# A change to a kernel

A Trainium2 kernel in raw Bass. Each change is traced through the code before it is run; then its result is given, and at the end why.

## The inputs

From the reference program:

~~~python
D_MODEL = 1024
BATCH = 1
SEQ = 1024
DEPTH = 1
DEC_BATCH = 8
DEC_SEQ = 4
PAST_LEN = 8192
PAGE_SIZE = 128
HGRN_KD = 128
HGRN_HEADS = D_MODEL // HGRN_KD
HGRN_VD = D_MODEL // HGRN_HEADS
HGRN_K = HGRN_HEADS * HGRN_KD
HGRN_V = HGRN_HEADS * HGRN_VD
CHUNK = 16
CONV_DIM = D_MODEL
CONV_WIDTH = 31
D_FF = -(-8 * D_MODEL // (3 * 256)) * 256
EPS = 1e-6
IN_SIZES = (HGRN_K, HGRN_K, HGRN_V, HGRN_V, CONV_DIM, CONV_DIM, D_MODEL, D_MODEL)
IN_COLS = sum(IN_SIZES)
IN_SPLITS = tuple(int(s) for s in np.cumsum(IN_SIZES)[:-1])
kernel_name = "hgrn2_conformer_gated_hybrid_step"
_drawn_inputs = setup_inputs
def setup_inputs(seed: int = 0) -> dict:
    key = jax.random.key(seed)
    ks = jax.random.split(key, 24)
    f32 = jnp.float32
    nrm = lambda k, shape, s: jax.random.normal(k, shape, f32) * s
    d = D_MODEL
    return {
        "x_prompt": nrm(ks[0], (BATCH, SEQ, d), 1.0),
        "x_sample": nrm(ks[1], (DEC_BATCH, DEC_SEQ, d), 1.0),
        "state_hgrn": nrm(ks[2], (DEPTH, DEC_BATCH, HGRN_HEADS, HGRN_KD, HGRN_VD), 0.5),
        "state_conv": nrm(ks[3], (DEPTH, DEC_BATCH, CONV_WIDTH - 1, CONV_DIM), 0.5),
        "c_prompt": nrm(ks[4], (BATCH, d), 1.0),
        "c_sample": nrm(ks[5], (DEC_BATCH, d), 1.0),
        "w_ada": nrm(ks[6], (DEPTH, d, 6 * d), 0.5 * d ** -0.5),
        "b_ada": nrm(ks[7], (DEPTH, 6 * d), 0.02),
        "norm_mix_w": 1.0 + nrm(ks[8], (DEPTH, d), 0.02),
        "w_in": nrm(ks[9], (DEPTH, d, IN_COLS), d ** -0.5),
        "b_in": nrm(ks[10], (DEPTH, IN_COLS), 0.02),
        "lb_logits": nrm(ks[11], (DEPTH + 1, HGRN_K), 1.0),
        "hgrn_norm_w": 1.0 + nrm(ks[12], (DEPTH, HGRN_V), 0.02),
        "conv_dw_w": nrm(ks[13], (DEPTH, CONV_WIDTH, CONV_DIM), CONV_WIDTH ** -0.5),
        "conv_dw_b": nrm(ks[14], (DEPTH, CONV_DIM), 0.02),
        "conv_ln_w": 1.0 + nrm(ks[15], (DEPTH, CONV_DIM), 0.02),
        "conv_ln_b": nrm(ks[16], (DEPTH, CONV_DIM), 0.02),
        "w_out": nrm(ks[17], (DEPTH, HGRN_V + CONV_DIM, d), (HGRN_V + CONV_DIM) ** -0.5),
        "norm_ffn_w": 1.0 + nrm(ks[18], (DEPTH, d), 0.02),
        "w_ffn_in": nrm(ks[19], (DEPTH, d, 2 * D_FF), d ** -0.5),
        "w_ffn_out": nrm(ks[20], (DEPTH, D_FF, d), D_FF ** -0.5),
        "norm_final_w": 1.0 + nrm(ks[21], (d,), 0.02),
    }
def setup_inputs(seed=0):
    import zlib
    import numpy as np
    out = dict(_drawn_inputs(seed))
    spreads = {}
    factors = {'norm_mix_w': 2.902,
     'hgrn_norm_w': 8.0,
     'conv_dw_b': 8.0,
     'conv_ln_w': 8.0,
     'conv_ln_b': 8.0,
     'norm_ffn_w': 8.0,
     'norm_final_w': 2.747}
    for name, (base, spread) in spreads.items():
        noise = np.random.default_rng([zlib.crc32(name.encode()), seed]).standard_normal(out[name].shape)
        drawn = base * np.exp(spread * noise) if base else spread * noise
        out[name] = __import__('jax').numpy.asarray(drawn.astype(out[name].dtype))
    for name, factor in factors.items():
        out[name] = (out[name] * factor).astype(out[name].dtype)
    return out
~~~

## The kernel

This version passes the check below. Parts that the changes do not touch are left out, as marked.

~~~python
from contextlib import ExitStack
import concourse.bass as bass
from concourse import mybir
F32, F32R, I32 = mybir.dt.float32, mybir.dt.float32r, mybir.dt.int32
ACT = mybir.ActivationFunctionType
ALU = mybir.AluOpType
ds = bass.ds
P = 128
D = 1024
NJ = D // P
TP = 1024
NS, LS = 8, 4
TS = NS * LS
T = TP + TS
# ... lines 15 to 24 left out
NSEQ = 1 + NS
# ... lines 26 to 28 left out
NT = len(ORDER)
# ... lines 30 to 44 left out
ADA_COL, BACK_COL = 384, 368
# ... lines 46 to 49 left out
LAST = ([("rec", n) for n in range(5)] + [("mu", n) for n in range(3)] + [("rec", n) for n in range(5, 20)]
        + [("lnss", 0)] + [("rec", 20)] + [("lnr", n) for n in range(3)]
        + [("rec", n) for n in range(21, NFILL)])
# ... lines 53 to 57 left out
ZT = NT * NJ
Z_OUT = ZT + NJ
# ... lines 60 to 68 left out
P0_C, P0_VEC, P0_X = 0, 1, 2
# ... lines 70 to 76 left out
class Idx:
    def __init__(self, n, i=None, per=0):
        assert per % 2 == 0
        self.n, self.i, self.per = n, i, per
    def __add__(self, m):
        return Idx(self.n + m, self.i, self.per)
    @property
    def v(self):
        return self.n if self.i is None else self.i * self.per + self.n
    @property
    def half(self):
        return self.n // 2 if self.i is None else self.i * (self.per // 2) + self.n // 2
    @property
    def par(self):
        return self.n % 2
# ... lines 92 to 117 left out
        self.eng, self.chain, self.n, self.last, self.met = eng, chain, 0, None, met
    def do(self, ins):
        ins.then_inc(self.chain, 1)
        self.n += 1
        self.last = (self.chain, self.n)
    def tell(self, ins, sem, value):
        ins.then_inc(sem, 1)
        self.last = (sem, value)
# ... lines 126 to 135 left out
        self.n, self.last = 0, None
def program(nc, x_prompt, x_sample, state_hgrn, state_conv, c_prompt, c_sample, w_ada, b_ada, norm_mix_w, w_in, b_in,
# ... lines 138 to 147 left out
    class Place:
        def __init__(self, start, end):
            self.p, self.end, self.where = start, end, {}
        def __call__(self, name, shape, dt=F32):
            n = 4
            for s in shape[1:]:
                n *= s
            self.where[name] = self.p
            t = at(name, shape, dt, self.p)
            self.p += (n + 31) // 32 * 32
            assert self.p <= self.end, (name, self.p, self.end)
            return t
    EIGHT = NJ * T * 4
# ... lines 161 to 167 stand in the diff
    m_lo = [at("m_lo_a", [P, NJ, T], F32R, A1), at("m_lo_b", [P, NJ, T], F32R, A2)]
    m_hi = [at("m_hi_a", [P, NJ, T], F32R, C1), at("m_hi_b", [P, NJ, T], F32R, B1)]
    x2 = at("x2", [P, NJ, T], F32, C2)
    h2_hi, h2_lo = at("h2_hi", [P, NJ, T], F32R, A1), at("h2_lo", [P, NJ, T], F32R, A2)
    act_hi, act_lo = at("act_hi", [P, NF, GW], F32R, B1), at("act_lo", [P, NF, GW], F32R, B1 + NF * GW * 4)
    h2buf = at("h2buf", [P, GW], F32, B1 + 2 * NF * GW * 4)
    ystage = at("ystage", [P, D], F32, B1 + (2 * NF + 1) * GW * 4)
    w_raw = [at(f"w_raw{i}", [P, 8, P], F32, WR + i * 4096) for i in range(2)]
    w_hi = [at(f"w_hi{i}", [P, 8, P], F32R, WR + (2 + i) * 4096) for i in range(2)]
    w_lo = [at(f"w_lo{i}", [P, 8, P], F32R, WR + (4 + i) * 4096) for i in range(2)]
    d = Place(DD, END)
    ta, tb = d("ta", [P, T]), d("tb", [P, T])
    tab = (ta, tb)
# ... lines 181 to 189 stand in the diff
    ms9, rs9 = d("ms9", [P, NC + 1]), d("rs9", [P, NC + 1])
    r = Place(C1, WR)
    att = r("att", [P, NC, P])
    vtok, ktok = r("vtok", [P, NC, P]), r("ktok", [P, NC, P])
    S, S0 = r("S", [P, NC, P]), r("S0", [P, NS, P])
    k, qd, f = (r(n, [P, T]) for n in ("k", "qd", "f"))
    sqs, k0s, k1s, q0s, q1s = (r(n, [P, TS]) for n in ("sqs", "k0s", "k1s", "q0s", "q1s"))
    assert r.p <= C2
    r.p = C2
    q, v = r("q", [P, T]), r("v", [P, T])
    tot = r("tot", [P, T])
    up, us = r("up", [P, UT]), r("us", [P, NS, US])
    O, gate, aw = r("O", [P, T]), r("gate", [P, T]), r("aw", [P, 8, P])
    tail = r("tail", [P, HIST + TS])
    att_s = r("att_s", [TS, TS])
    vtok_s, ktok_s = r("vtok_s", [TS, P]), r("ktok_s", [TS, P])
# ... lines 206 to 212 stand in the diff
    murow = at("murow", [P, T], F32, r.where["up"])
    e = Place(C1, WR)
    ada_w = [e(f"ada_w{i}", [P, 8, 2 * P]) for i in range(2)]
    xrow = [e(f"xrow{i}", [P, D]) for i in range(XBUF)]
    hrow = e("hrow", [NS // 2 * HIST, 2, D])
    ht = e("ht", [P, NJ, NS * HIST])
    crow, csig = e("crow", [NSEQ, D]), e("csig", [NSEQ, D])
    vrow = e("vrow", [P, 4, P])
    xsq = e("xsq", [P, T])
    hbuf = (ta, tb, xsq)
    Z = [ctx.enter_context(nc.psum_tensor(f"Z{i}", [P, G, 512], F32)) for i in range(2)]
    R = [ctx.enter_context(nc.psum_tensor(f"R{i}", [P, 512], F32)) for i in range(2)]
    def sem(name):
        return ctx.enter_context(nc.semaphore(name))
# ... lines 227 to 229 left out
    w_hi_ready, w_split = sem("w_hi_ready"), sem("w_split")
# ... lines 231 to 240 left out
    met = (const_ready, 2)
# ... lines 242 to 266 left out
    def zfree(tile):
        return z_free[tile.par], tile.half + 1
    def loaded(b):
        return w_loaded[b.par], (b.half + 1) * 16
    def z3(par):
        return Z[par][:, :, 0:GW]
# ... lines 273 to 293 left out
    def p0_bank(n):
        return Z[n // 3 % 2][:, n % 3, :]
    def rec7(n):
        return Idx(REC7 + LAST_AT[("rec", n)])
    with ctx:
        block = ctx.enter_context(nc.Block())
        @block.sync
        def _(sp):
            def load_block(b, src, n=8):
                wait_apart(sp, met, w_split, b.v if b.i is None and b.n < 2 else (b + (-1)).v)
                sp.dma_start(w_raw[b.par][:, 0:n, :], src).then_inc(w_loaded[b.par], 16)
            sp.dma_start(crow[0:1, :], c_prompt).then_inc(c_loaded, 16)
            sp.dma_start(crow[1:NSEQ, :], c_sample).then_inc(c_loaded, 16)
# ... lines 307 to 313 left out
            def load_ada_cols(n):
                if n >= 2:
                    sp.wait_ge(adaw_used, n - 1)
                sp.dma_start(ada_w[n % 2][:, :, :], wada_v[:, :, n * 2 * P:(n + 1) * 2 * P]) \
# ... lines 318 to 353 left out
            def load_ada(hh, p):
                sp.dma_start(aw[:, :, :], wada_v[:, :, ds(hh.v * P + (G1 + p) * D, P)]).then_inc(ada_loaded, 16)
# ... lines 356 to 399 left out
            def body(h, t0, f, rec):
                for j in range(NT):
                    load_block(t0 + j, win_v[:, :, ds(h.v * P + ORDER[j] * D, P)]) if not (
                        h.i is None and h.n == 0 and j < 2) else None
                    if j == 1:
# ... lines 405 to 407 left out
                        if not rec:
                            load_ada(h, 0)
                    early = h.i is None and h.n < 2
                    recurrence_io(j, h + (-1) if rec else None, f,
# ... lines 412 to 414 left out
            for j in range(NJ):
                load_block(Idx(ZT + j), win_v[:, :, SGB * D + j * P:SGB * D + (j + 1) * P])
# ... lines 417 to 423 left out
                if j >= 3:
                    sp.wait_ge(*zfree(Idx(ZT + j - 3)))
# ... lines 426 to 436 left out
            for b in range(2):
                load_block(Idx(Z_OUT + b), wout_v[:, b * 8:b * 8 + 8, 0:P])
                j = NJ - 3 + b
                sp.wait_ge(*zfree(Idx(ZT + j)))
# ... lines 441 to 451 left out
            sp.wait_ge(*zfree(Idx(ZT + j)))
# ... lines 453 to 458 left out
            def load_residual(j):
                wait(sp, x2_summed, (j + (-1)).v)
                sp.dma_start(tab[j.par][:, :], xt_dram[ds(j.v, 1), :, :].rearrange("o p t -> (o p) t")) \
                    .then_inc(xr_loaded[j.par], 16)
# ... lines 463 to 520 left out
        def _(pe):
            mm, transpose = nc.tensor.matmul, nc.tensor.transpose
            pe.wait_ge(const_ready, 2)
            def fill0(n):
                if n >= 6:
                    pe.wait_ge(p0_evac, n - 5)
                return p0_bank(n)
            pe.wait_ge(c_ready, 1)
            bank = fill0(P0_C)
            for j in range(NJ):
                last = transpose(bank[:, j * NSEQ:(j + 1) * NSEQ], crow[:, j * P:(j + 1) * P], ident[0:NSEQ, 0:NSEQ])
            last.then_inc(p0_done, 1)
            pe.wait_ge(rows_loaded, 16 * 12)
            bank, col = fill0(P0_VEC), 0
            for tile, n in enumerate((NVA, NVB, NDW // 2, NDW // 2)):
                last = transpose(bank[:, col:col + n], vrow[0:n, tile, :], ident[0:n, 0:n])
                col += n
            last.then_inc(p0_done, 1)
            def ada_cols(n):
                pe.wait_ge(adaw_loaded[n % 2], 16 * (n // 2 + 1))
# ... lines 541 to 547 stand in the diff
            for t in range(NC + 1):
                pe.wait_ge(x_loaded[t % XBUF], 16 * (t // XBUF + 1))
                m = P if t < NC else TS
                for hf in range(2):
                    bank = fill0(P0_X + 2 * t + hf)
                    for j in range(4):
                        last = transpose(bank[:, j * m:(j + 1) * m],
                                         xrow[t % XBUF][0:m, (4 * hf + j) * P:(4 * hf + j + 1) * P], ident[0:m, 0:m])
                    last.then_inc(p0_done, 1)
# ... lines 557 to 570 left out
            for j in range(2 * NJ):
                last = transpose(bank[:, j * NSEQ:(j + 1) * NSEQ],
                                 tab[j // NJ][0:NSEQ, j % NJ * P:(j % NJ + 1) * P], ident[0:NSEQ, 0:NSEQ])
            last.then_inc(p0_done, 1)
            pe.wait_ge(rms_ready, 1)
            for n, (t0, w) in enumerate(ROW_PARTS):
                bank = fill0(P0_ROWS + n)
                for c in range(0, w, P):
                    m = min(P, w - c)
                    last = mm(bank[:, c:c + m], rs9[0:m, (t0 + c) // P:(t0 + c) // P + 1].to_broadcast([m, P]),
                              ident[0:m, 0:m], start=True, stop=True)
                last.then_inc(p0_done, 1)
            def products(b, outs, n, hi, lo, first, last_block, at_slot=None, slots=(), before_row=None):
                whi, wlo = w_hi[b.par], w_lo[b.par]
                pe.wait_ge(w_split, b.v + 1)
                for kt in range(n):
                    if before_row is not None:
                        before_row(kt)
                    for m, (w, x) in enumerate(((whi, hi), (whi, lo), (wlo, hi))):
                        for g, out in enumerate(outs):
                            last = mm(out, w[:, kt, :], x(kt, g), start=first and kt == 0 and m == 0,
                                      stop=last_block and kt == n - 1 and m == 2)
                    if kt == n - 1:
                        last.then_inc(block_done, 1)
                    for s in range(slots.count(kt)):
                        at_slot()
            def z_tile(b, at_slot=None, slots=(), before_row=None):
# ... lines 598 to 602 left out
                products(b, [Z[t.par][:, g, 0:GW] for g in range(G)], NJ,
                         lambda kt, g: h_hi[:, kt, g * GW:(g + 1) * GW], lambda kt, g: h_lo[:, kt, g * GW:(g + 1) * GW],
                         True, True, at_slot, slots, before_row)
            def small(fill):
                if not (fill.i is None and fill.n < 2):
                    pe.wait_ge(fill_evac, (fill + (-1)).v)
                return R[fill.par]
            def tr(out, in_, m):
                return transpose(out, in_, ident[0:m, 0:m])
# ... lines 612 to 620 stand in the diff
                    m = min(P, w - c)
                    i = (t0 + c) // P
                    last = mm(bank[:, c:c + m], recips[0:m, i:i + 1].to_broadcast([m, P]), ident[0:m, 0:m],
                              start=True, stop=True)
                return last
            def rec_fill(n, hh, fill, of):
                def ready(m):
                    pe.wait_ge(operands_ready, hh.v * NREADY + m)
                def read(m):
                    pe.wait_ge(fill_evac, of(m).v + 1)
                bank = small(fill)
                if n in (N_VT0, N_VT1):
                    if n == N_VT0:
                        pe.wait_ge(*zfree(Idx(NT * hh.n + ORDER.index(SV), hh.i, NT * hh.per)))
                    for c in range(4):
                        cc = c + 4 * (n - N_VT0)
                        last = tr(bank[:, c * P:(c + 1) * P], v[:, cc * P:(cc + 1) * P], P)
                elif n == N_MISC:
                    pe.wait_ge(u_ready, hh.v + 1)
                    tr(bank[0:TS, 0:P], v[:, TP:T], P)
                    last = tr(bank[0:HIST + TS, P:2 * P], tail[:, :], P)
                elif n in (N_DG0, N_DG1):
                    ready(R_START)
                    for c in range(4):
                        cc = (c + 4 * (n - N_DG0)) * P
                        last = mm(bank[:, c * P:(c + 1) * P], k[:, cc:cc + P], q[:, cc:cc + P], start=True, stop=True)
                elif N_LV <= n < N_LV + LV:
                    lv = n - N_LV
                    ready(R_START if lv == 0 else R_LEVEL + lv - 1)
                    for c in range(NC):
                        last = mm(bank[:, c * HB:(c + 1) * HB], k[:, c * P:(c + 1) * P],
                                  halves(qd[:, c * P:(c + 1) * P], 1 << lv, 1), start=True, stop=True)
                elif n == N_SATT:
                    ready(R_LEVEL + 1)
                    mm(bank[0:TS, 0:TS], k0s[:, :], q[:, TP:T], start=True, stop=True)
                    mm(bank[0:TS, TS:2 * TS], k0s[:, :], q0s[:, :], start=True, stop=True)
                    last = mm(bank[0:TS, 2 * TS:3 * TS], k1s[:, :], q1s[:, :], start=True, stop=True)
                elif n in (N_KT0, N_KT1):
                    ready(R_LEVEL + LV - 1)
                    for c in range(4):
                        cc = c + 4 * (n - N_KT0)
                        last = tr(bank[:, c * P:(c + 1) * P], k[:, cc * P:(cc + 1) * P], P)
                elif n == N_KTS:
                    last = tr(bank[0:TS, 0:P], k[:, TP:T], P)
                elif n in (N_KV0, N_KV1):
                    read(N_KT0 + n - N_KV0)
                    for c in range(4):
                        cc = c + 4 * (n - N_KV0)
                        last = mm(bank[:, c * P:(c + 1) * P], ktok[:, cc, :], vtok[:, cc, :], start=True, stop=True)
                elif n in (N_O0, N_O1):
                    read(N_KV0 + n - N_O0)
                    for c in range(4):
                        cc = c + 4 * (n - N_O0)
                        out = bank[:, c * P:(c + 1) * P]
                        last = mm(out, vtok[:, cc, :], att[:, cc, :], start=True, stop=cc == 0)
                        if cc:
                            last = mm(out, S[:, cc - 1, :], qd[:, cc * P:(cc + 1) * P], start=False, stop=True)
                elif n == N_OS:
                    pe.wait_ge(s0_loaded, (hh.v + 1) * 16)
                    mm(bank[:, 0:TS], vtok_s[:, :], att_s[:, :], start=True, stop=False)
                    for s in range(NS):
                        last = mm(bank[:, s * LS:(s + 1) * LS], S0[:, s, :], qd[:, TP + s * LS:TP + (s + 1) * LS],
                                  start=False, stop=s == NS - 1)
                elif n in (N_KVS0, N_KVS1):
                    hf = 0 if n == N_KVS0 else 1
                    ready(R_VBLK)
                    last = mm(bank[:, :], ktok_s[:, :], vblk[:, 4 * hf:4 * hf + 4, :], start=True, stop=True)
                elif n == N_SS:
                    pe.wait_ge(square_ready, hh.v + 1)
                    for c in range(NC):
                        mm(bank[:, c:c + 1], sqp[:, c * P:(c + 1) * P], ones[:, :], start=True, stop=True)
                    last = mm(bank[0:TS, NC:NC + 1], sqs[:, :], ones[:, :], start=True, stop=True)
                else:
                    if n == N_R0:
# ... lines 695 to 701 stand in the diff
            def token_sums(bank, row, n):
                for c in range(0, n, P):
                    m = min(P, n - c)
                    last = mm(bank[0:m, c // P:c // P + 1], row[:, c:c + m], ones[:, :], start=True, stop=True)
                return last
            def body(h, t0, f, rec):
                at = [0]
                def slot():
                    n = fill_in_slot(at[0])
                    if rec and n is not None:
                        rec_fill(n, h + (-1), f + n, lambda m: f + m)
                    at[0] += 1
                for j in range(NT):
                    first = h.i is None and h.n == 0 and j == 0
                    z_tile(t0 + j, slot, (1, 3, 5, 7), (lambda kt: pe.wait_ge(h_ready, kt + 1)) if first else None)
            heads(pe, body, lambda: None)
            at = [0]
            def last_slot():
# ... lines 720 to 725 left out
                if kind == "rec":
# ... lines 727 to 729 left out
                if kind == "mu":
# ... lines 731 to 733 left out
                    last = mm(bank[:, 0:w], ones[:, :].to_broadcast([P, P]), ysum[:, t0:t0 + w], start=True, stop=True)
# ... lines 735 to 742 left out
            for j in range(NJ):
                z_tile(Idx(ZT + j), last_slot, LAST_AFTER)
            def out_tile(ft):
                t = Idx(Z_OUT + ft.n, ft.i, ft.per)
                pe.wait_ge(*zfree(t + (-2)))
                for kk in range(2):
                    b = Idx(Z_OUT + 2 * ft.n + kk, ft.i, 2 * ft.per)
                    products(b, [Z[t.par][:, g, 0:GW] for g in range(G)], NJ,
                             lambda kt, g: m_hi[kk][:, kt, g * GW:(g + 1) * GW],
                             lambda kt, g: m_lo[kk][:, kt, g * GW:(g + 1) * GW], kk == 0, kk == 1,
                             before_row=lambda kt: pe.wait_ge(m_split, kk * NJ + kt + 1))
# ... lines 754 to 765 left out
            def tail_fill(g, n):
# ... lines 767 to 774 left out
                else:
# ... lines 776 to 778 left out
                    for j in range(4):
                        last = tr(bank[0:m, j * P:(j + 1) * P], x2[:, 4 * hf + j, g * GW + c0:g * GW + c0 + m], P)
                last.then_inc(fill_done, 1)
            for g in range(G):
                cols = slice(g * GW, (g + 1) * GW)
                def in_tile(f, beside=None):
                    t = Idx(T_FFN + T_GRP * g + f.n, f.i, f.per)
                    pe.wait_ge(*zfree(t + (-2)))
                    for kk in range(2):
                        products(Idx(B_FFN + B_GRP * g + 2 * f.n + kk, f.i, 2 * f.per), [Z[t.par][:, kk, 0:GW]], NJ,
                                 lambda kt, _: h2_hi[:, kt, cols], lambda kt, _: h2_lo[:, kt, cols], True, True,
                                 before_row=(lambda kt: pe.wait_ge(h2_ready, kt + 1)) if g == 0 else None)
# ... lines 791 to 800 left out
                def hidden(kk):
                    return lambda kt: pe.wait_ge(a_ready, NF * g + 8 * kk + kt + 1)
                with pe.Fori(0, NJ // 2) as i:
                    for n in range(2):
                        t = Idx(T_FFN + T_GRP * g + NF + n, i, 2)
                        pe.wait_ge(*zfree(t + (-2)))
                        for kk in range(3):
                            products(Idx(B_FFN + B_GRP * g + 2 * NF + 3 * n + kk, i, 6), [Z[t.par][:, 0, 0:GW]],
                                     OUT_K[kk], lambda kt, _: act_hi[:, 8 * kk + kt, :],
                                     lambda kt, _: act_lo[:, 8 * kk + kt, :], kk == 0, kk == 2,
                                     before_row=hidden(kk) if n == 0 else None)
            for n in range(R_Y_GRP):
                tail_fill(G - 1, n)
        @block.vector
        def _(dve):
            V = nc.vector
            st = Steps(dve, vchain, met)
            dve.wait_ge(c_loaded, 32)
            dve.wait_ge(csig_ready, 1)
            st.tell(V.tensor_tensor(crow[:, :], crow[:, :], csig[:, :], ALU.mult), c_ready, 1)
# ... lines 821 to 827 stand in the diff
                st.do(V.tensor_scalar(am[:, :, :], mod[:, sec * NJ:(sec + 1) * NJ, :], 1.0, None, ALU.add))
                st.settle()
                st.do(V.tensor_tensor(am[:, :, :], am[:, :, :], vec[:, w:w + NJ].unsqueeze(2).to_broadcast(
                    [P, NJ, NSEQ]), ALU.mult))
            l0, l1 = vec[:, V_LB0:V_LB0 + NJ], vec[:, V_LB1:V_LB1 + NJ]
            st.settle()
            st.do(V.tensor_tensor(lbs[:, 3, :], l0, l1, ALU.max))
            st.settle()
            st.do(V.tensor_tensor(lbs[:, 0, :], l0, lbs[:, 3, :], ALU.subtract))
            st.tell(V.tensor_tensor(lbs[:, 1, :], l1, lbs[:, 3, :], ALU.subtract), lb_in, 1)
            for t in range(NC + 1):
                m = P if t < NC else TS
                for hf in range(2):
                    n = P0_X + 2 * t + hf
                    evac0(n, xt[:, 4 * hf:4 * hf + 4, t * P:t * P + m],
                          p0_bank(n)[:, 0:4 * m].rearrange("p (j t) -> p j t", j=4))
                if t < 8:
                    dve.wait_ge(adaw_used, t + 1)
                    st.tell(V.tensor_copy(tab[t // 4][0:NSEQ, t % 4 * 2 * P:(t % 4 + 1) * 2 * P],
                                          R[t % 2][0:NSEQ, 0:2 * P]),
# ... lines 848 to 852 left out
            for n in range(4):
                evac0(P0_HIST + n, ht[:, 2 * n:2 * n + 2, :].rearrange("p j w -> p (j w)"),
                      p0_bank(P0_HIST + n)[:, 0:2 * NS * HIST])
            dve.wait_ge(p0_done, P0_ADA + 1)
            st.tell(V.tensor_tensor(mod[:, 0:2 * NJ, :],
                                    p0_bank(P0_ADA)[:, 0:2 * NJ * NSEQ].rearrange("p (j s) -> p j s", s=NSEQ),
                                    vec[:, V_ADA:V_ADA + 2 * NJ].unsqueeze(2).to_broadcast([P, 2 * NJ, NSEQ]),
# ... lines 860 to 869 left out
            st.do(V.tensor_scalar(lbs[:, 2, :], lbs[:, 0, :], 1.0, None, ALU.subtract))
# ... lines 871 to 873 left out
            for n, (t0, w) in enumerate(ROW_PARTS):
                evac0(P0_ROWS + n, ysum[:, t0:t0 + w], p0_bank(P0_ROWS + n)[:, 0:w])
            def modulate(out, x, row, j, shift, t0, t1, full, count):
# ... lines 877 to 884 left out
                st.settle()
                st.do(V.tensor_tensor(s, s, per_seq(am[:, j, 1:NSEQ]), ALU.mult))
                st.settle()
                st.tell(V.tensor_tensor(s, s, per_seq(mod[:, shift * NJ + j, 1:NSEQ]), ALU.add), full, count)
            st.settle()
            for j in range(NJ):
                wait(dve, h_ready, j - 2)
                modulate(hbuf[j % 3][:, 0:T], xt[:, j, :], ysum[:, :], j, SH1, 0, T, h_full, j + 1)
            dve.wait_ge(h_ready, NJ)
# ... lines 894 to 899 stand in the diff
                st.do(V.tensor_copy(k0s[:, :], k[:, TP:T]))
                st.settle()
                st.tell(V.tensor_copy(q0s[:, :], qd[:, TP:T]), operands_ready, hh.v * NREADY + R_START)
            def rec_totals():
                for lv in range(1, LV + 1):
                    if lv > 1:
                        st.settle()
                    below = totals(lv - 1)[:, 0:2 * (TP >> lv) if lv > 2 else None]
                    n = (TP >> lv) + ((TS >> lv) if lv <= 2 else 0)
# ... lines 909 to 924 left out
            def rec_evac(n, hh, fill):
                bank = R[fill.par]
                done = (fill_evac, fill.v + 1)
                def four(ap):
                    return ap.rearrange("p (c n) -> p c n", c=4)
                if n in (N_DG0, N_DG1):
                    wait_apart(dve, met, fill_done, fill.v + 1)
                else:
                    dve.wait_ge(fill_done, fill.v + 1)
                if n in ADA_BACK:
                    sec = (G1 + ADA_BACK[n]) * NJ
# ... lines 936 to 942 stand in the diff
                        rec_start(hh)
                elif n == N_MISC:
                    if not (hh.i is None and hh.n == 0):
                        wait(dve, u_stored, hh.v * 32)
                    st.do(V.tensor_copy(vtok_s[:, :], bank[0:TS, 0:P]))
                    st.tell(V.tensor_copy(urow[:, :], bank[0:HIST + TS, P:2 * P]), *done)
                    rec_totals()
                elif n in (N_DG0, N_DG1):
                    c = 4 * (n - N_DG0)
# ... lines 952 to 1040 left out
            def tile_read(j, h, t0):
                t = t0 + j
                kind = ORDER[j]
                if kind in (SQ, SOG):
                    dve.wait_ge(sig_ready, h.v * 2 + (1 if kind == SQ else 2))
                    out = q if kind == SQ else tb
                    st.tell(V.scalar_tensor_tensor(g3(out[:, :]), z3(t.par), column(V_BIN + kind * NJ, h.v),
                                                   g3(tb[:, :]), ALU.add, ALU.mult), *zfree(t))
                elif kind == SF:
                    dve.wait_ge(*zfree(t))
                    st.do(V.tensor_scalar(f[:, :], ta[:, :], lbcol(1, h.v), lbcol(0, h.v), ALU.mult, ALU.add))
                    st.tell(V.tensor_scalar(k[:, :], ta[:, :], lbcol(2, h.v), lbcol(1, h.v), ALU.mult, ALU.add),
                            fk_ready, h.v + 1)
            def body(h, t0, fl, rec):
# ... lines 1055 to 1060 stand in the diff
                        slot = SLOTS * j + s
                        n = fill_in_slot(slot)
                        if n == 0 and rec and h.i is None:
                            dve.wait_ge(masks_ready, 1)
                        if rec and n is not None:
                            rec_evac(n, hh, fl + n)
                        if slot >= CONV_SLOT and n not in (N_OS, N_SS):
                            for tap in (next(taps, None), next(taps, None)):
                                if tap is not None:
# ... lines 1070 to 1072 left out
            def centre(j):
                st.settle()
                st.tell(V.tensor_tensor(yb[:, j, :], yb[:, j, :], murow[:, :], ALU.subtract), centred, j + 1)
# ... lines 1076 to 1079 left out
            for n, (kind, m) in enumerate(LAST):
                fill = Idx(REC7 + n)
                bank = R[fill.par]
                if kind == "rec":
# ... lines 1084 to 1114 left out
            def merged_low(m):
                dve.wait_ge(m_hi_ready, m + 1)
                st.tell(V.tensor_tensor(m_lo[m // NJ][:, m % NJ, :], mraw[m % MBUF][:, :],
                                        m_hi[m // NJ][:, m % NJ, :].bitcast(F32), ALU.subtract), m_split, m + 1)
# ... lines 1119 to 1131 left out
            def gated_add(out, base, psum, sec, j, t0, t1):
# ... lines 1133 to 1139 left out
                return [lambda: V.scalar_tensor_tensor(*prompt),
                        lambda: V.tensor_tensor(tmp, s, per_seq(row[:, 1:NSEQ]), ALU.mult),
                        lambda: V.tensor_tensor(so, sb, tmp, ALU.add)]
            rowtmp = masks[:, 0, :].bitcast(F32)
            def out_tile(ft):
                t = Idx(Z_OUT + ft.n, ft.i, ft.per)
                dve.wait_ge(block_done, (Idx(Z_OUT + 2 * ft.n + 1, ft.i, 2 * ft.per)).v + 1)
                dve.wait_ge(xr_loaded[ft.par], (ft.half + 1) * 16)
                res, out = tab[ft.par], at_head(x2, ft.v)
                todo = []
                for g in range(G):
                    a, b = g * GW, (g + 1) * GW
                    todo += gated_add(out[:, a:b], res[:, a:b], Z[t.par][:, g, 0:GW], G1, ft.v, a, b)
# ... lines 1153 to 1157 left out
                        st.do(make())
                dve.wait_ge(x2_squared, ft.v + 1)
                st.tell(V.tensor_tensor(ysum[:, :], ysum[:, :], res[:, :], ALU.add), x2_summed, ft.v + 1)
            with dve.Fori(0, NJ // 2) as i:
                for n in range(2):
                    out_tile(Idx(n, i, 2))
                st.restart()
            def mean_squares(bank, parts, div, fill):
                dve.wait_ge(fill_done, fill + 1)
# ... lines 1167 to 1176 stand in the diff
            mean_squares(R[R_X2 % 2], ((P, slice(0, NC)), (TS, slice(NC, NC + 1))), D, R_X2)
            scales(SC2, V_FFN)
            dve.wait_ge(x2_root, 1)
            st.do(V.reciprocal(rs9[:, 0:NC], rs9[:, 0:NC]))
            st.tell(V.reciprocal(rs9[0:TS, NC:NC + 1], rs9[0:TS, NC:NC + 1]), x2_recip, 1)
            def x2_rows(n):
                fill = R_X2 + 1 + n
                t0, w = ROW_PARTS[n]
                dve.wait_ge(fill_done, fill + 1)
                st.tell(V.tensor_copy(ysum[:, t0:t0 + w], R[fill % 2][:, 0:w]), fill_evac, fill + 1)
# ... lines 1187 to 1193 left out
            def tail_evac(g, n):
                fill = R_Y + R_Y_GRP * g + n
                if n == 0:
                    mean_squares(R[fill % 2], ((P, slice(0, 2)), (GW - 2 * P, slice(2, 3))), D, fill)
                    return
                dve.wait_ge(fill_done, fill + 1)
                if n == 1:
                    for j in range(NJ):
                        x = x2[:, j, g * GW:(g + 1) * GW]
                        ins = V.scalar_tensor_tensor(x, x, vec[:, V_FIN + j:V_FIN + j + 1], R[fill % 2][:, 0:GW],
# ... lines 1204 to 1214 left out
                st.tell(V.tensor_copy(out[0:m, hf * 512:(hf + 1) * 512], R[fill % 2][0:m, :]), fill_evac, fill + 1)
# ... lines 1216 to 1219 left out
            for g in range(G):
                def in_tile(f):
# ... lines 1222 to 1224 left out
                    sg, a = (buf[:, f.par * GW:(f.par + 1) * GW] for buf in (ta, tb))
                    low(b + 2)
                    dve.wait_ge(g_sig, count)
                    st.do(V.tensor_tensor(sg, sg, Z[t.par][:, 0, 0:GW], ALU.mult))
                    dve.wait_ge(block_done, (b + 2).v)
                    st.settle()
                    st.tell(V.tensor_tensor(a, sg, Z[t.par][:, 1, 0:GW], ALU.mult), *zfree(t))
                    low(b + 3)
                    dve.wait_ge(a_hi_ready, count)
                    st.tell(V.tensor_tensor(at_hidden(act_lo, f), a, at_hidden(act_hi, f).bitcast(F32), ALU.subtract),
# ... lines 1235 to 1253 left out
                def ffn_out(n, i, last_pass):
# ... lines 1255 to 1258 left out
                    for kk in range(3):
                        if not (last_pass and 3 * n + kk + 2 >= 3 * NJ):
                            low(b + (kk + 2), OUT_K[(kk + 2) % 3])
# ... lines 1262 to 1264 left out
                    todo = gated_add(x, x, Z[t.par][:, 0, 0:GW], G2, j.v, a, e)
# ... lines 1266 to 1292 left out
        def _(act):
            A = nc.scalar.activation
            def hi(b, n=8):
# ... lines 1296 to 1298 left out
                A(w_hi[b.par][:, 0:n, :], w_raw[b.par][:, 0:n, :], ACT.Copy).then_inc(w_hi_ready, 1)
# ... lines 1300 to 1326 left out
            def tile_read(kind, h, t, before):
                if not (t.i is None and t.n < 0):
                    act.wait_ge(block_done, t.v + 1)
                z, bias = z3(t.par), column(V_BIN + kind * NJ, h.v)
# ... lines 1331 to 1357 left out
            def body(h, t0, f, rec):
                for j in range(NT):
                    hi(t0 + (j + 1))
                    if j:
                        tile_read(ORDER[j - 1], h, t0 + (j - 1), f if rec else None)
                    elif rec:
                        tile_read(SGA, h + (-1), t0 + (-1), None)
                    if j == 5 and rec:
# ... lines 1366 to 1369 left out
            def gate_b(n):
                t = Idx(ZT + n)
# ... lines 1372 to 1375 left out
                A(g3(tab[n % 2][:, :]), z3(t.par), ACT.Sigmoid, bias=column(V_BIN + SGB * NJ, n)) \
# ... lines 1377 to 1400 left out
            for j in range(NJ):
                hi(Idx(ZT + j + 1))
                if j == 0:
                    tile_read(SGA, Idx(NJ - 1), Idx(ZT - 1), None)
# ... lines 1405 to 1444 left out
            for g in range(G):
                def in_tile(f):
                    t = Idx(T_FFN + T_GRP * g + f.n, f.i, f.per)
                    b = Idx(B_FFN + B_GRP * g + 2 * f.n, f.i, 2 * f.per)
                    sg, a = (buf[:, f.par * GW:(f.par + 1) * GW] for buf in (ta, tb))
                    hi(b + 2)
                    A(sg, Z[t.par][:, 0, 0:GW], ACT.Sigmoid).then_inc(g_sig, 1)
# ... lines 1452 to 1477 left out
                    for n in range(NJ - 2, NJ):
                        ffn_out(n, None, True)
            tail_root(G - 1)
        @block.gpsimd
        def _(pool):
            Q = nc.gpsimd
            st = Steps(pool, gchain, met)
            def low(b):
                pool.wait_ge(w_hi_ready, b.v + 1)
# ... lines 1487 to 1493 stand in the diff
                                    pattern=[[-1, P]], channel_multiplier=1), const_ready, 2)
            low(Idx(0))
            for j in range(NJ):
                pool.wait_ge(h_hi_ready, j + 1)
                st.tell(Q.tensor_tensor(h_lo[:, j, :], hbuf[j % 3][:, 0:T], h_hi[:, j, :].bitcast(F32), ALU.subtract),
                        h_ready, j + 1)
            pool.wait_ge(h_ready, NJ)
            pool.wait_ge(adaw_used, 8)
            pool.wait_ge(x_squared, NC + 1)
            pool.wait_ge(ht_stored, 16)
            pool.wait_ge(xt_stored, 16)
            st.do(Q.memset(up[:, 0:HIST], 0.0))
            low(Idx(1))
            st.restart()
            def make_masks():
                for buf in (att[:, :, :], att_s[:, :], smask[:, :, :].bitcast(F32)):
                    st.do(Q.memset(buf, 0.0))
                for buf in (masks[:, :, :].bitcast(F32), bmask[:, :]):
                    st.do(Q.memset(buf, 1.0))
                def select(ap, op, fill, base, pattern, channel):
                    st.settle()
                    st.do(Q.affine_select(out=ap, in_=ap, compare_op=op, fill=fill, base=base, pattern=pattern,
                                          channel_multiplier=channel))
                for lv in range(LV):
                    b = 1 << lv
                    ap = masks[:, lv, :].bitcast(F32)
                    select(ap, ALU.is_ge, 0.0, 0, [[-2 * b, HB // b], [0, b]], 1)
                    select(ap, ALU.is_ge, 0.0, b - 1, [[2 * b, HB // b], [0, b]], -1)
                one = smask[:, 0, :].bitcast(F32)
                select(one, ALU.not_equal, 1.0, 0, [[-1, TS]], 1)
                one = smask[:, 1, :].bitcast(F32).rearrange("p (n two) -> p n two", two=2)[:, :, 1]
                select(one, ALU.not_equal, 1.0, 0, [[-2, TS // 2]], 1)
                one = smask[:, 2, :].bitcast(F32).rearrange("p (n four) -> p n four", four=4)[:, :, 2:4]
                st.do(Q.memset(one, 1.0))
# ... lines 1528 to 1536 stand in the diff
            def gates(h, t0):
                pool.wait_ge(*zfree(t0 + (-2)))
                pool.wait_ge(*zfree(t0 + (-1)))
                wait(pool, operands_ready, NREADY * (h.v - 1))
                st.tell(Q.tensor_tensor(gate[:, :], ta[:, :], tb[:, :], ALU.mult), gate_ready, h.v)
            def channel_sum(h):
                pool.wait_ge(conv_done, h.v)
                y = at_head(yb, h.v - 1)
                if h.i is None and h.n == 1:
                    st.tell(Q.tensor_copy(ysum[:, :], y), ysum_ready, 1)
                else:
                    pool.wait_ge(ysum_ready, h.v - 1)
                    st.tell(Q.tensor_tensor(ysum[:, :], ysum[:, :], y, ALU.add), ysum_ready, h.v)
            def glu(h, t0, f, rec):
                pool.wait_ge(*zfree(t0 + 1))
                wait(pool, conv_done, h.v)
                if rec:
                    pool.wait_ge(fill_done, (f + N_MISC).v + 1)
                st.do(Q.tensor_tensor(up[:, HIST:UT], ta[:, 0:TP], tb[:, 0:TP], ALU.mult))
                st.do(Q.tensor_tensor(us[:, :, HIST:US], seqs(ta[:, TP:T]), seqs(tb[:, TP:T]), ALU.mult))
                st.do(Q.tensor_tensor(tail[:, 0:HIST], ta[:, TP - HIST:TP], tb[:, TP - HIST:TP], ALU.mult))
# ... lines 1558 to 1565 stand in the diff
                        gates(h, t0)
                    if j == 1 and rec:
                        channel_sum(h)
                    if j == 2:
                        glu(h, t0, f, rec)
            heads(pool, body, st.restart)
            for j in range(NJ):
                low(Idx(ZT + j + 1))
                if j == 0:
                    gates(Idx(NJ), Idx(ZT))
                    channel_sum(Idx(NJ))
                if j in (3, 4):
                    for n in range(1, 4) if j == 3 else range(4, NJ):
                        pool.wait_ge(ln_squared, n + 1)
                        if n > 1:
                            pool.wait_ge(ln_added, n - 1)
                        st.tell(Q.tensor_tensor(ysum[:, :], ysum[:, :], (v, f)[n % 2][:, :], ALU.add), ln_added, n)
            low(Idx(Z_OUT + 1))
            pool.wait_ge(ln_done, NJ)
            for m in range(NJ, 2 * NJ):
                pool.wait_ge(m_loaded[m % MBUF], 16 * (m // MBUF + 1))
                st.tell(Q.tensor_tensor(mraw[m % MBUF][:, :], mraw[m % MBUF][:, :], yb[:, m - NJ, :], ALU.mult),
                        m_prod, m - NJ + 1)
            for b in range(Z_OUT + 2, B_FFN):
                low(Idx(b))
            for j in range(NJ):
                pool.wait_ge(h2_hi_ready, j + 1)
                st.tell(Q.tensor_tensor(h2_lo[:, j, 0:GW], tab[j % 2][:, 0:GW], h2_hi[:, j, 0:GW].bitcast(F32),
                                        ALU.subtract), h2_ready, j + 1)
            pool.wait_ge(fill_evac, R_X2 + 1 + len(ROW_PARTS))
            for g in range(1, G):
                for j in range(NJ):
# ... lines 1598 to 1601 left out
                    st.do(Q.tensor_tensor(h2buf[:, :], x2[:, j, a:b], ysum[:, a:b], ALU.mult))
                    st.settle()
                    st.do(Q.tensor_scalar(h2buf[:, 0:n], h2buf[:, 0:n], am[:, j, 0:1], mod[:, sec, 0:1],
                                          ALU.mult, ALU.add))
                    if n < GW:
                        s = seqs(h2buf[:, n:GW])
                        st.do(Q.tensor_tensor(s, s, per_seq(am[:, j, 1:NSEQ]), ALU.mult))
                        st.settle()
                        st.do(Q.tensor_tensor(s, s, per_seq(mod[:, sec, 1:NSEQ]), ALU.add))
                    st.settle()
                    st.do(Q.tensor_copy(h2_hi[:, j, a:b], h2buf[:, :]))
                    st.settle()
                    st.tell(Q.tensor_tensor(h2_lo[:, j, a:b], h2buf[:, :], h2_hi[:, j, a:b].bitcast(F32),
                                            ALU.subtract), h2_ready, NJ * g + j + 1)
_INS = ("x_prompt", "x_sample", "state_hgrn", "state_conv", "c_prompt", "c_sample", "w_ada", "b_ada", "norm_mix_w",
        "w_in", "b_in", "lb_logits", "hgrn_norm_w", "conv_dw_w", "conv_dw_b", "conv_ln_w", "conv_ln_b", "w_out",
        "norm_ffn_w", "w_ffn_in", "w_ffn_out", "norm_final_w")
_OUTS = ((1, TP, D), (NS, LS, D), (1, 1, NJ, P, P), (1, 1, HIST, D), (1, NS, NJ, P, P), (1, NS, HIST, D))
def kernel(**inputs):
# ... lines 1621 to 1627 stand in the diff
        arrays[f"in_{name}_dram"] = a
        args.append(nc.dram_tensor(f"in_{name}_dram", a.shape, F32, kind="ExternalInput").ap())
    for n, shape in enumerate(_OUTS):
        args.append(nc.dram_tensor(f"out_{n}_dram", shape, F32, kind="ExternalOutput").ap())
    program(nc, *args)
    r = _run(nc, [arrays], core_ids=[0])
    return tuple(r.results[0][f"out_{n}_dram"] for n in range(len(_OUTS)))
~~~

## The check

Each version is built for the chip and then run in the instruction-level simulator with its race detector on. The run must end, and the outputs must be finite and agree with the reference within bounds. A version can fail by a data race, a semaphore race, a deadlock, NaN or inf, wrong values, a read of memory that it has not written, or a refusal by the build. The simulator fills memory that was never written with NaN and refuses most reads of bytes that still belong to an earlier tile.

## Change 1, to the kernel above

~~~diff
--- before.py
+++ after.py
@@ -161,7 +161,6 @@
     A1 = 16512
     A2, B1, C1, C2, WR = (A1 + n * EIGHT for n in range(1, 6))
     DD, END = WR + 6 * 4096, nc.sbuf_usable_end
-    LOW = (nc.sbuf_base + 31) // 32 * 32
     h_hi, h_lo = at("h_hi", [P, NJ, T], F32R, A1), at("h_lo", [P, NJ, T], F32R, A2)
     xt = at("xt", [P, NJ, T], F32, B1)
     yb = at("yb", [P, NJ, T], F32, B1)
@@ -181,9 +180,7 @@
     ysum = d("ysum", [P, T])
     vec = d("vec", [P, NVEC])
     mod = d("mod", [P, 6 * NJ, NSEQ])
-    low_place = Place(LOW, A1)
-    ct = low_place("ct", [P, NJ, P // 4])
-    fold = low_place("fold", [P, NSEQ])
+    ct = d("ct", [P, NJ, NSEQ])
     ident, ones = d("ident", [P, P]), d("ones", [P, 1])
     am = d("am", [P, NJ, NSEQ])
     lbs = d("lbs", [P, 4, NJ])
@@ -206,7 +203,7 @@
     urow = r("urow", [HIST + TS, P])
     smask, bmask = r("smask", [TS, 3, TS], I32), r("bmask", [TS, NS])
     masks = d("masks", [P, LV, HB], I32)
-    arow = r("arow", [P, P])
+    arow = r("arow", [NSEQ, P])
     sqp = at("sqp", [P, TP], F32, r.where["vtok"])
     vblk = at("vblk", [TS, NS, P], F32, r.where["ktok"])
     mraw = [at(f"mraw{i}", [P, T], F32, r.where[n]) for i, n in enumerate(("up", "gate", "tot", "O"))]
@@ -541,7 +538,7 @@
                 if n >= 2:
                     pe.wait_ge(adaw_read, n - 1)
                 for kt in range(NJ):
-                    last = mm(R[n % 2][0:NSEQ, 0:2 * P], ct[:, kt, 0:NSEQ], ada_w[n % 2][:, kt, :],
+                    last = mm(R[n % 2][0:NSEQ, 0:2 * P], ct[:, kt, :], ada_w[n % 2][:, kt, :],
                               start=kt == 0, stop=kt == NJ - 1)
                 last.then_inc(adaw_used, 1)
             pe.wait_ge(p0_evac, P0_C + 1)
@@ -612,9 +609,8 @@
             def ada(bank, hh, p):
                 pe.wait_ge(ada_loaded, (hh.v * NADA + (p + 1)) * 16)
                 for kt in range(NJ):
-                    group = 32 * (kt % 4)
-                    last = mm(bank[group:group + 32, ADA_COL:ADA_COL + P], ct[:, kt, :], aw[:, kt, :], start=kt < 4,
-                              stop=kt >= 4)
+                    last = mm(bank[0:NSEQ, ADA_COL:ADA_COL + P], ct[:, kt, :], aw[:, kt, :], start=kt == 0,
+                              stop=kt == NJ - 1)
                 return last
             def rows_of(bank, t0, w, recips):
                 for c in range(0, w, P):
@@ -695,7 +691,7 @@
                         ready(R_RMS)
                     last = rows_of(bank, *ROW_PARTS[n - N_R0], rs9)
                 if n in ADA_BACK:
-                    last = mm(bank[:, BACK_COL:BACK_COL + NSEQ], arow[:, :], fold[:, :], start=True, stop=True)
+                    last = tr(bank[:, BACK_COL:BACK_COL + NSEQ], arow[:, :], NSEQ)
                 if n in ADA_AT:
                     last = ada(bank, hh, ADA_AT[n])
                 last.then_inc(fill_done, 1)
@@ -821,7 +817,7 @@
             def evac0(n, out, in_):
                 dve.wait_ge(p0_done, n + 1)
                 st.tell(V.tensor_copy(out, in_), p0_evac, n + 1)
-            evac0(P0_C, ct[:, :, 0:NSEQ], p0_bank(P0_C)[:, 0:NJ * NSEQ].rearrange("p (j s) -> p j s", s=NSEQ))
+            evac0(P0_C, ct[:, :, :], p0_bank(P0_C)[:, 0:NJ * NSEQ].rearrange("p (j s) -> p j s", s=NSEQ))
             evac0(P0_VEC, vec[:, :], p0_bank(P0_VEC)[:, 0:NVEC])
             def scales(sec, w):
                 st.settle()
@@ -894,6 +890,10 @@
             dve.wait_ge(xt_stored, 16)
             dve.wait_ge(ht_stored, 16)
             st.restart()
+            def low(b, n=8):
+                dve.wait_ge(w_hi_ready, b.v + 1)
+                st.tell(V.tensor_tensor(w_lo[b.par][:, 0:n, :], w_raw[b.par][:, 0:n, :],
+                                        w_hi[b.par][:, 0:n, :].bitcast(F32), ALU.subtract), w_split, b.v + 1)
             def rec_start(hh):
                 st.settle()
                 st.do(V.tensor_tensor(qd[:, :], q[:, :], f[:, :], ALU.mult))
@@ -936,7 +936,7 @@
                     st.do(V.tensor_scalar(mod[:, ds(sec + hh.v, 1), :].rearrange("p o s -> p (o s)"),
                                           bank[:, BACK_COL:BACK_COL + NSEQ], column(V_ADA + sec, hh.v), None, ALU.add))
                 if n in ADA_AT:
-                    st.do(V.tensor_copy(arow[:, :], bank[:, ADA_COL:ADA_COL + P]))
+                    st.do(V.tensor_copy(arow[:, :], bank[0:NSEQ, ADA_COL:ADA_COL + P]))
                 if n in (N_VT0, N_VT1):
                     st.tell(V.tensor_copy(vtok[:, 4 * n:4 * n + 4, :], four(bank[:, :])), *done)
                     if n == N_VT0:
@@ -1055,6 +1055,8 @@
                 taps = iter(range(TAPS))
                 hh = h + (-1)
                 for j in range(NT):
+                    if rec or j:
+                        low(t0 + (j + 1))
                     if j:
                         tile_read(j - 1, h, t0)
                     for s in range(SLOTS):
@@ -1167,10 +1169,6 @@
                 for n, (m, cols) in enumerate(parts):
                     ins = V.tensor_scalar(ms9[0:m, cols], bank[0:m, cols], 1.0 / div, EPS, ALU.mult, ALU.add)
                     st.do(ins) if n < len(parts) - 1 else st.tell(ins, fill_evac, fill + 1)
-            def low(b, n=8):
-                dve.wait_ge(w_hi_ready, b.v + 1)
-                st.tell(V.tensor_tensor(w_lo[b.par][:, 0:n, :], w_raw[b.par][:, 0:n, :],
-                                        w_hi[b.par][:, 0:n, :].bitcast(F32), ALU.subtract), w_split, b.v + 1)
             dve.wait_ge(w_split, B_FFN)
             low(Idx(B_FFN))
             low(Idx(B_FFN + 1))
@@ -1487,7 +1485,6 @@
                 st.tell(Q.tensor_tensor(w_lo[b.par][:, :, :], w_raw[b.par][:, :, :], w_hi[b.par][:, :, :].bitcast(F32),
                                         ALU.subtract), w_split, b.v + 1)
             st.tell(Q.memset(ones[:, :], 1.0), const_ready, 1)
-            st.do(Q.memset(ct[:, :, :], 0.0))
             st.do(Q.memset(ident[:, :], 0.0))
             st.settle()
             st.tell(Q.affine_select(out=ident[:, :], in_=ident[:, :], compare_op=ALU.not_equal, fill=1.0, base=0,
@@ -1528,9 +1525,6 @@
                 select(one, ALU.is_ge, 0.0, 0, [[-4, NS], [0, 2]], 1)
                 select(one, ALU.is_ge, 0.0, 1, [[4, NS], [0, 2]], -1)
                 select(bmask[:, :], ALU.is_ge, 0.0, 0, [[-LS, NS]], 1)
-                st.do(Q.memset(fold[:, :], 0.0))
-                for group in range(0, P, 32):
-                    select(fold[:, :], ALU.not_equal, 1.0, -group, [[-1, NSEQ]], 1)
                 st.settle()
                 st.tell(Q.affine_select(out=bmask[:, :], in_=bmask[:, :], compare_op=ALU.is_ge, fill=0.0, base=LS - 1,
                                         pattern=[[LS, NS]], channel_multiplier=-1), masks_ready, 1)
@@ -1558,8 +1552,6 @@
                 st.tell(Q.tensor_tensor(tail[:, HIST:HIST + TS], ta[:, TP:T], tb[:, TP:T], ALU.mult), u_ready, h.v + 1)
             def body(h, t0, f, rec):
                 for j in range(NT):
-                    if rec or j:
-                        low(t0 + (j + 1))
                     if j == 3 and not rec:
                         make_masks()
                     if j == 0 and rec:
@@ -1621,7 +1613,7 @@
     import numpy as _np
     import concourse.bacc as _bacc
     from concourse.bass_utils import run_bass_kernel_spmd as _run
-    nc = _bacc.Bacc("TRN2", target_bir_lowering=False, num_devices=1, dynamic_dma_scratch_size=1024)
+    nc = _bacc.Bacc("TRN2", target_bir_lowering=False, num_devices=1)
     arrays, args = {}, []
     for name in _INS:
         a = _np.ascontiguousarray(inputs[name])
~~~

### Trace

1. The diff, in order:
 - `LOW` goes, and `low_place` with it. `ct` becomes `[P, NJ, NSEQ]` in `d`; `fold` is deleted.
 - `arow` shrinks to 9 partitions.
 - `ada_cols` takes `ct[:, kt, :]`.
 - `ada` accumulates 8 matmuls into `bank[0:9, 384:512]` instead of four 32-row groups.
 - The back product becomes a transpose into columns 368..376.
 - `evac0(P0_C, ...)` writes all of `ct`.
 - DVE's `low` is defined earlier and called in DVE's `body`; Pool's `body` loses its call. This touches `w_lo`, `w_hi_ready`, `w_split`.
 - The `arow` copy reads 9 partitions.
 - The Pool memsets of `ct` and `fold` go.
 - The DMA scratch argument returns to its default.

2. Space. Per partition, `EIGHT` = 8·1056·4 = 33792, so `WR` = 16512 + 5·33792 = 185472 and `DD` = 210048. The active end from the Trainium skill's SBUF page is 224 KiB = 229376, which leaves 19328 bytes if `END` is that. Visible `d` entries are `ta`, `tb`, `ysum` 12672, `mod` 1728, `ct` 288, `ident` 512, `ones` 32, `am` 288, `lbs` 128, `ms9` and `rs9` 128: 15776. `vec` and `masks` depend on constants in left-out lines. Counting the parameters gives 432 columns for `vec` (1728 bytes), and 7 levels of 64 give 1792 for `masks`: 19296 in all. That fits by 32 bytes under those readings. The low end also fits: 16384 bytes of scratch lie below 16512. No printed line shows an overflow.

3. `ct`. Does any read meet unwritten bytes? `evac0(P0_C, ct[:, :, :], ...)` writes 8·9 columns, all of the tile, on 128 partitions. `ada_cols` waits `p0_evac, P0_C + 1`. The padding that once needed a memset no longer exists. `fold` has no remaining reader in the diff.

4. `ada`. For kt = 0 `start` is true and for kt = 7 `stop` is true, all into one 9-row region. The first matmul clears the bits of its bank and quadrant 0. The other results in the bank come from groups already finished, and cleared bits do not alter data. The columns 368..376 and 384..511 are disjoint. The back step `tr(bank[:, 368:377], arow[:, :], 9)` uses `ident[0:9, 0:9]`, with fp32 in and out, giving `[128, 9]` as the `mod` update reads. The `arow` copy writes 9 rows, all that the transpose reads. This closes with legal shapes and the same sum in another order.

5. Pool without `low` in `body`. Do removed waits protect `make_masks` or `glu`? Before `body`, Pool has waited `h_ready` NJ, `adaw_used` 8, `x_squared`, `ht_stored` and `xt_stored`, which cover the phase-0 buffer under `att`. `glu` still waits `zfree(t0 + 1)`, `conv_done` and, with `rec`, `fill_done`. `gates` keeps its `zfree` waits. Those paths do not rely on the removed `w_hi_ready` waits.

6. DVE `low` against deadlock. At a middle trip, j = 3 of a `rec` head, DVE waits `w_hi_ready` t0+5, that is ACT's `hi(t0 + 4)`, which comes before ACT's own tile read. If `hi` waits for the last user of its slot, that is PE block t0+2. Its fills were evacuated in DVE trip j = 2. PE block t0+3 needs `w_split` t0+4, given by DVE's `low(t0 + 3)` at the head of trip 2. No cycle appears.

7. Handover of `w_split` at the start. Pool issues `low(Idx(0))` and `low(Idx(1))`, increments meant as 1 and 2. DVE, head 0, skips j = 0 and at j = 1 issues `low(Idx(2))`, meant as 3. Does anything put DVE's increment after Pool's second? DVE waits `w_hi_ready` 3. ACT's `hi(2)` needs raw block 2, whose load waits `w_split` ≥ b−1 = 1, met by `low(0)`. Reuse of `w_hi[0]` needs PE block 0, which also needs only `w_split` ≥ 1. ACT's lines 1296 to 1298 are left out; no data need makes them wait for block 1's split. DVE's last waits on other engines before `body` are `h_ready` NJ, `xt_stored` and `ht_stored`, all of which Pool itself waits on before `low(1)`, so none is a signal after `low(1)`. Head 0 has `rec` false, so no fill ties PE to DVE either.

8. Consequence. PE's block 1 runs `pe.wait_ge(w_split, 2)`. Pool's `low(0)` plus DVE's `low(2)` also make 2, with Pool still between its memset of `up` and `low(1)`. PE may then read `w_lo[1]` before it is written. The load of block 3 waits for the same value 2 and may overwrite `w_raw[1]` while `low(1)` reads it. In the old code Pool alone did these increments, in queue order. The later handover keeps an explicit `dve.wait_ge(w_split, B_FFN)`; nothing like it stands before `low(2)`.

9. Handover back, DVE `low(ZT)` to Pool `low(ZT + 1)`. The load of ZT+1 waits only `w_split` ≥ ZT, which by itself does not include `low(ZT)`. Here `rec` is true, so PE's block ZT−1 has slots for fills at kt 1, 3 and 5. A third fill waits for an evacuation that DVE issues after `low(ZT)`. If those slots are filled, `block_done` carries the order; the slot table is left out. This one is weaker than the first.

10. Weighing. The `ada` rewrite, `ct`, `arow` and the masks hold, and space appears to fit closely. In the likely timing Pool's `low(1)` is far ahead, since block 0's products must run first, so values would probably come out right. A detector that follows order rather than timing would see two engines incrementing `w_split` unordered around the wait for 2. The forecast is a semaphore race at the first handover; the reservation is ACT's unseen waits in `hi`.

Verdict before the run: it fails with a semaphore race (chance of passing: 37 in 100).

### Result

The version failed with a semaphore race.

~~~text
SemaphoreRace: DVE (I-8323) increments semaphore 103:w_split from 2 to 3 and is not ordered after SP (I-200)'s wait for it >= 2, which can be met by Pool (I-12730) (incremented it to 2) and also by this update: on hardware the wait may pass after either.
~~~

## Why change 1 failed

Another version passed the same check. Against the failing version:

~~~diff
--- before.py
+++ after.py
@@ -1055,8 +1055,7 @@
                 taps = iter(range(TAPS))
                 hh = h + (-1)
                 for j in range(NT):
-                    if rec or j:
-                        low(t0 + (j + 1))
+                    low(t0 + (j + 1))
                     if j:
                         tile_read(j - 1, h, t0)
                     for s in range(SLOTS):
@@ -1500,7 +1499,6 @@
             pool.wait_ge(ht_stored, 16)
             pool.wait_ge(xt_stored, 16)
             st.do(Q.memset(up[:, 0:HIST], 0.0))
-            low(Idx(1))
             st.restart()
             def make_masks():
                 for buf in (att[:, :, :], att_s[:, :], smask[:, :, :].bitcast(F32)):
@@ -1561,6 +1559,7 @@
                     if j == 2:
                         glu(h, t0, f, rec)
             heads(pool, body, st.restart)
+            pool.wait_ge(w_split, ZT + 1)
             for j in range(NJ):
                 low(Idx(ZT + j + 1))
                 if j == 0:
~~~

Before its heads, Pool still issues `low(Idx(1))`, while in head 0 DVE, under `if rec or j:`, first issues `low(t0 + (j + 1))` at j = 1, which is `low(Idx(2))`. Pool's `low(Idx(0))` makes `w_split` 1. DVE follows that through `dve.wait_ge(h_ready, NJ)`, but no printed line puts its next increment after Pool's second.

SP waits for `w_split` >= 2, likely in `load_block` for block 3, where `(b + (-1)).v` is 2. Pool's second increment makes 2; if DVE's comes first, it makes 2 instead. The run saw Pool reach 2 and DVE go 2 to 3, with that update unordered after SP's wait. Rule, from the message and the repair: an update that could equally meet a wait must be ordered after that wait, or after the update meant to meet it.

Before the change, Pool alone made these increments, in queue order. The repair drops Pool's `low(Idx(1))` and makes DVE's call unconditional, so DVE makes both 2 and 3 in its own order: a cure.

A chip could be harmed, though no chip run shows it. The Trainium skill's architecture page says engines run in parallel and synchronize only through semaphores, so SP could refill `w_raw[1]` under Pool's read, and PE, waiting for 2, could read `w_lo[1]` too early.

The trace in hindsight. The forecast and its cause were right: steps 7 and 8 decided it. Step 8 named the wait for 2 by block 3's load, likely the wait in the message. 

The space sum in step 2 recounts to 19296 bytes, but `vec` and `masks` rested on left-out lines; the run began, so nothing refused it. Steps 6 and 7 rested on ACT's unseen waits in `hi`; the message settles that they do not order the pair.

Step 9's second handover, DVE's `low(ZT)` to Pool's `low(ZT + 1)`, was not reported. The passing version closes it with `pool.wait_ge(w_split, ZT + 1)`; whether it would fail alone is not run.

To carry over. When part of a chain of increments on one semaphore moves to another engine, check at each handover that the new engine's first increment is ordered after the old engine's last one, or after the waits which that last one serves.
